# A change to a kernel

A Trainium2 kernel in raw Bass. Each change is traced through the code before it is run; then its result is given, and at the end why.

## The inputs

From the reference program:

~~~python
D_MODEL = 1024
BATCH = 1
SEQ = 512
DEPTH = 2
N_MIXERS = 2
D_FF = 4 * D_MODEL
NORM_EPS = 1e-6
GLA_HEADS = 4
GLA_DK = D_MODEL // 2 // GLA_HEADS
GLA_DV = D_MODEL // GLA_HEADS
GLA_GATE_RANK = 16
GLA_TAU = 16.0
GLA_CHUNK = 64
GLA_IN = 2 * GLA_HEADS * GLA_DK + 2 * D_MODEL + GLA_GATE_RANK
DIFF_HEADS = 8
DIFF_DH = D_MODEL // DIFF_HEADS // 2
DIFF_DV = 2 * DIFF_DH
DIFF_IN = 3 * D_MODEL
ROPE_THETA = 500000.0
ROPE_DIM = DIFF_DH // 4
Q_BLOCK = 128
N_GLA = (DEPTH + 1) // 2
N_DIFF = DEPTH // 2
DEPTH_2 = 1
CHUNK = 64
A_HEADS = 4
A_HEAD_DIM = 128
A_WIDTH = A_HEADS * A_HEAD_DIM
A_KV_RANK = 128
IDX_HEADS = 8
IDX_DIM = 64
TOPK_MAX = 256
B_HEADS = 4
B_KEY_DIM = 128
B_VAL_DIM = 128
B_WIDTH = B_HEADS * B_VAL_DIM
B_FORGET = B_HEADS * B_KEY_DIM
D_MIX = A_WIDTH + B_WIDTH
REL_BUCKETS = 32
REL_MAX_DIST = 256
DEEPNORM_ALPHA = (2.0 * DEPTH_2) ** 0.25
DEEPNORM_BETA = (8.0 * DEPTH_2) ** -0.25
LN_EPS = 1e-5
RMS_EPS = 1e-6
_drawn_inputs = setup_inputs
def setup_inputs(seed=0):
    out = dict(first_inputs(seed))
    for name, value in second_inputs(seed + 1).items():
        if name != "x":
            out[name + "_2"] = value
    return out
def setup_inputs(seed=0):
    import zlib
    import numpy as np
    out = dict(_drawn_inputs(seed))
    spreads = {}
    factors = {'gla_b_a': 4.622,
     'gla_b_r': 8.0,
     'gla_norm_g': 5.562,
     'diff_subln_g': 5.791,
     'w_uk_2': 3.377,
     'kv_norm_g_2': 8.0,
     'rel_bias_2': 8.0,
     'lb_logits_2': 5.344,
     'hgrn_norm_g_2': 5.994,
     'ln_b_2': 2.869}
    for name, (base, spread) in spreads.items():
        noise = np.random.default_rng([zlib.crc32(name.encode()), seed]).standard_normal(out[name].shape)
        drawn = base * np.exp(spread * noise) if base else spread * noise
        out[name] = __import__('jax').numpy.asarray(drawn.astype(out[name].dtype))
    for name, factor in factors.items():
        out[name] = (out[name] * factor).astype(out[name].dtype)
    return out
~~~

## The kernel

This version passes the check below. Parts that the changes do not touch are left out, as marked.

~~~python
import math
from contextlib import ExitStack
import numpy as np
import concourse.bass as bass
from concourse import mybir
F = mybir.dt.float32
R = mybir.dt.float32r
I32 = mybir.dt.int32
U32 = mybir.dt.uint32
ALU = mybir.AluOpType
ACT = mybir.ActivationFunctionType
AX = mybir.AxisListType
P = 128
T = 512
EPS = 1e-6
LN_EPS = 1e-5
LAMBDA_INIT = 0.8 - 0.6 * math.exp(-0.3)
ALPHA = 2.0 ** 0.25
# ... lines 19 to 26 left out
VEC = {"n00": (0, 8), "n01": (8, 8), "n10": (16, 8), "n11": (24, 8), "fin": (32, 8),
       "ada_b": (40, 96), "b_a": (136, 4), "b_r": (140, 8), "gla_g": (148, 2), "sub_g": (150, 1),
       "kv_g": (151, 1), "hg_g": (152, 4), "lb": (156, 8)}
NVEC = 164
CON = {"scan": (0, 512), "lev": (512, 7 * 128), "ident": (1408, 128), "tri": (1536, 128),
       "adm": (1664, 128), "cau": (1792, 128), "freq": (1920, 1)}
NCON = 1921
# ... lines 34 to 44 left out
class Signals:
# ... lines 46 to 49 left out
        self.new, self.sems, self.count, self.table, self.engine, self.order = new, {}, {}, {}, "", 0
# ... lines 51 to 53 left out
        self.engine, self.order = engine, 0
# ... lines 55 to 58 left out
    def done(self, name, *key):
        stage = self.STAGES.get(name.split("_")[0])
        of = f"{stage}_{self.engine}" if stage else name
        self.order += 1
        return self.count_up(of, name, key, 1, self.engine, self.order)
    def landed(self, name, *key):
        return self.count_up("dma_" + name, name, key, 16, "", 0)
# ... lines 66 to 70 left out
    def at(self, name, *key):
        return (name, key) + self.table.get((name, key), ("", 0, "", 0))
# ... lines 73 to 78 left out
    def wait_ge(self, *events):
        if not self.real:
            return
        for name, key, of, value, engine, order in events:
            assert value > 0, (name, key)
            if value <= self.value.get(of, 0) or engine and order <= self.order.get(engine, 0):
                continue
            self.op.wait_ge(self.sig.sem(of), value)
            self.value[of] = value
            if engine:
                self.order[engine] = order
# ... lines 90 to 94 left out
    def take(self, key, *ends):
        i = self.n % len(self.bufs)
        self.n += 1
        self.place[key] = i
        before, self.ends[i] = self.ends.get(i, self.first), ends
        return self.bufs[i], [self.sig.at(*e) for e in before]
    def buf(self, key):
        return self.bufs[self.place.get(key, 0)]
# ... lines 103 to 126 left out
HALF = (slice(0, T // 2), slice(T // 2, T))
# ... lines 128 to 158 left out
ADA_TILES = [(0, 8 * a + j) for j in range(8) for a in (1, 0)] + [(t // 48, t % 48) for t in range(16, 96)]
# ... lines 160 to 172 left out
def build(nc, D, out):
    ctx = ExitStack()
    with ctx:
        sig = Signals(lambda n: ctx.enter_context(nc.semaphore(n)))
        at, done, landed = sig.at, sig.done, sig.landed
        def sb(name, shape, dt=F, c=ctx):
            return c.enter_context(nc.sbuf_tensor("sb_" + name, shape, dt))
        X = sb("X", [P, 8, T])
        Hh, Hl = sb("Hh", [P, 8, T], R), sb("Hl", [P, 8, T], R)
        Oh, Ol = sb("Oh", [P, 8, T], R), sb("Ol", [P, 8, T], R)
        with ExitStack() as place:
            Wh = sb("Wh", [P, 4, 8, 128], R, place)
        sb("three_of_Wh", [P, 3072])
        CB = sb("CB", [P, 1024])
        with ExitStack() as place:
            Wl = sb("Wl", [P, 4, 8, 128], R, place)
        sb("three_of_Wl", [P, 3072])
        con = sb("con", [P, NCON])
        RAW = sb("RAW", [P, 3, 1024])
        vec = sb("vec", [P, NVEC])
        ones = sb("ones", [P, 128])
# ... lines 194 to 199 stand in the diff
        SSQ = sb("SSQ", [P, T])
        RS = sb("RS", [P, T])
        TMA = sb("TMA", [P, 5, T])
        TMD = sb("TMD", [P, 2, T])
        hgs = sb("hgs", [P, 4])
        lst, lmv = sb("lst", [P, 4, 12]), sb("lmv", [P, 4, 4])
        PS = ctx.enter_context(nc.psum_tensor("PS", [P, 8, T], F))
        ada_ctx, gla_ctx, diff_ctx, third_ctx, later_ctx = (ExitStack() for _ in range(5))
        ARW = sb("ARW", [P, 3, 1024], c=ada_ctx)
        with gla_ctx:
            qd, ki, ksT, sct = (sb(n, [P, 2, T], c=gla_ctx) for n in ("qd", "ki", "ksT", "sct"))
            gvT, rg = sb("vT", [P, 2, 4, 256], c=gla_ctx), sb("rg", [P, 2, 2, T], c=gla_ctx)
            GS = sb("S", [P, 7, 256], c=gla_ctx)
            EX = sb("EX", [P, 2, 3, T], c=gla_ctx)
            gdec = sb("dec", [P, 4, 8], c=gla_ctx)
            al = sb("al", [16, T], c=gla_ctx)
            wa2 = sb("wa2", [16, T], c=gla_ctx)
# ... lines 217 to 222 left out
        with diff_ctx:
            dvT = sb("dvT", [P, 3, 4, 128], c=diff_ctx)
            RC, RSn = sb("ropec", [P, T], c=diff_ctx), sb("ropes", [P, T], c=diff_ctx)
            QK = sb("QK", [P, 2, 2, T], c=diff_ctx)
            WK = sb("WK", [P, 16, T], c=diff_ctx)
            dst = sb("st", [P, 8, 8], c=diff_ctx)
            lamb = sb("lamb", [P, 256], c=diff_ctx)
            lam2 = sb("lam2", [P, 8], c=diff_ctx)
            posi = sb("posi", [P, T], I32, c=diff_ctx)
        OV = lambda x, n: x[:, 2 * n:2 * n + 2, :].rearrange("p a (c m) -> p (a c) m", m=128)
# ... lines 233 to 238 stand in the diff
        exf = EX[:].rearrange("p a b t -> p (a b t)")
        AW += [exf[:, 1024 * n:1024 * n + 1024] for n in range(3)] + [GS[:].rearrange("p n v -> p (n v)")[:, 0:1024]]
        ada_ctx.close()
        SEL = sb("SEL", [P, 1152])
        MKP = sb("MK", [P, 1280])
        MK = [MKP[:, 64 * i * (i + 1):64 * (i + 1) * (i + 2)] for i in range(4)]
        cT, ctok = sb("cT", [P, T]), sb("ctok", [P, 4, 128])
        with later_ctx:
            WH, WL = (w + [sb(n, [P, 8, 128], R, later_ctx)[:]] for w, n in ((WH, "W4h"), (WL, "W4l")))
        WH += [Wh[:, 3]] + [OV(Hh, n) for n in range(4)]
        WL += [Wl[:, 3]] + [OV(Hl, n) for n in range(4)]
        K, Q, Bc, SH, vT = (sb(n, [P, 4, T]) for n in ("K2", "Q2", "B2", "SH", "vT2"))
        FB = sb("FB", [P, 6, T])
# ... lines 252 to 256 left out
        scr = nc.dram_tensor("scr", (4, 128, 640), F, kind="Internal").ap()
        XN = lambda i, j, s: TD.buf(("xn", i, s, j // 2))[:, HALF[j % 2]]
        rows_bank = lambda i, f: [PS[:, 1, :], G456.buf(("out", 0, 1)), PS[:, 0, :], PS[:, 7, :], G456.buf(("out", 2, 0)),
                                  TB.buf(("out", 2, 1)), G456.buf(("out", 3, 0)), TB.buf(("out", 3, 1))][2 * i + f]
        bank = lambda b: TB.buf(("turns", b)) if BANK[b] == "turns" else PS[:, BANK[b], :]
        ada_buf = lambda s: s % 11 if s < 16 else (s - 16) % 3
# ... lines 263 to 265 left out
        SCORES = lambda h, i: PS[:, 5:7, 0:256] if (h, i) == (7, 1) else {
# ... lines 267 to 272 left out
        TA = Ring(sig, [TMA[:, i, :] for i in range(5)])
        TD = Ring(sig, [TMD[:, i, :] for i in range(2)], ("cact",))
        TP = Ring(sig, [TMD[:, i, :] for i in range(2)], ("c_t",))
        LAT, LSQ = TMD[:, 0, :], TMD[:, 1, :]
        WA = Ring(sig, [WK[:, i, :] for i in range(13)])
# ... lines 278 to 285 left out
        V = lambda n, j=0, k=1: vec[:, VEC[n][0] + j:VEC[n][0] + j + k]
        C = lambda n: con[:, CON[n][0]:CON[n][0] + CON[n][1]]
        ident = C("ident")
# ... lines 289 to 296 left out
        TOK = [slice(i * 128, (i + 1) * 128) for i in range(4)]
# ... lines 298 to 304 left out
        AB = [(SC[:, 0, :], MOD[:, 0, 0:8], 0, 0), (SC[:, 1, :], MOD[:, 0, 24:32], 0, 1),
# ... lines 306 to 318 left out
        where = {"iq": D["in_iq"], "c": D["in_c"], "qa": D["in_q"], "ga": D["in_ag"], "q": D["in_b"], "f": D["in_b"][4:8],
                 "i": D["in_b"][8:12], "gb": D["in_b"][12:16]}
        PLAN += [(D["in_ik"], 72) if n == "ik" else (where[n][j], 128) for n, j in ORDER_2]
        PLAN += [(D["wo_2"][slot_of(TWO_WO + j) if j < 3 else j], 128) for j in range(8)]
        def sync_program(e):
            def weights(b):
                if b >= BLOCKS:
                    return
                src, m = PLAN[b]
                if b >= FIRST:
                    e.wait_ge(at("w_lo", raw_before(b)))
                e.op.dma_start(RAWS[raw_of(b)][:, 0:8 * m], src).then_inc(*landed(f"raw{raw_of(b)}", b))
            def ada(s):
                if s >= 11:
                    e.wait_ge(at("mod", *ADA_TILES[ada_before(s)]))
                e.op.dma_start(AW[ada_buf(s)], D["ada"][ADA_TILES[s]]).then_inc(*landed(f"ada{ada_buf(s)}", s))
            def slot(b):
                weights(b + 3)
                if b in ADA_AT:
                    ada(ADA_AT[b])
            def bias_table(h):
# ... lines 340 to 346 stand in the diff
                if n == 1:
                    e.op.dma_start(vec[:], D["vec"]).then_inc(*landed("vec"))
            for j in range(8):
                ada(2 * j)
                ada(2 * j + 1)
# ... lines 352 to 358 stand in the diff
            e.op.dma_start(relb[:], D["rel"]).then_inc(*landed("rel"))
            for b in range(FIRST, FIRST + 3):
                weights(b)
            for b in range(FIRST, MLP0):
                slot(b)
            e.wait_ge(at("proj", MLP0 - 1), at("o_lo", GLA_WO, 7))
            e.op.dma_start(posi[:], D["pos"].to_broadcast([P, T])).then_inc(*landed("pos"))
            e.op.dma_start(lamb[:], D["lam"].to_broadcast([P, 256])).then_inc(*landed("lam"))
            for b in range(MLP0, DIFF):
                slot(b)
            e.wait_ge(at("mod", 1, 47))
            e.op.dma_start(hot, D["hot"]).then_inc(*landed("hot"))
# ... lines 371 to 373 left out
            e.op.dma_start(wuk[:], D["w_uk"].rearrange("p (h r) -> p h r", h=4)).then_inc(*landed("wuk"))
            e.op.dma_start(wuv[:], D["w_uv"].rearrange("p (h r) -> p h r", h=4)).then_inc(*landed("wuv"))
            for b in range(MLP1, TWO):
                if MLP1 + 8 <= b < MLP1 + 13:
                    h = b - MLP1 - 8
                    e.wait_ge(at("rel_copy", h))
                    if h < 4:
                        e.op.dma_start(scr[h][:, 0:512], TA.buf(("rel", h))).then_inc(*landed(f"scr{h}", h))
                    else:
                        e.op.dma_start(scr.rearrange("h p n -> p h n")[:, :, 512:640],
                                       four(TA.buf(("rel", h)))).then_inc(*landed(f"scr{h}", h))
                slot(b)
            for n in range(30):
                if n == 4:
                    e.wait_ge(at("ik_row"))
                    e.op.dma_start(ik[64:128, :], ik[0:64, :]).then_inc(*landed("ik"))
# ... lines 390 to 404 left out
            for n, to in enumerate((LNG, LNB)):
                ap = D["ln"]
                e.op.dma_start(to, bass.AP(tensor=ap.tensor, offset=ap.offset + n * 1024,
                                           ap=[[0, 128], [1, 1024]])).then_inc(*landed("ln", n))
            for b in range(TWO_WO + 2, BLOCKS):
                slot(b)
            for i in range(4):
                for f in range(2):
                    fs = slice(f * T, (f + 1) * T)
                    e.wait_ge(at("y", i, f))
                    e.op.dma_start(out[TOK[i], fs], Y[i][:, fs]).then_inc(*landed("out", i, f))
            e.wait_ge(at("out", 3, 1))
        def pe_program(e):
            mm = e.op.matmul
            def open_block(b):
                e.wait_ge(at("w_hi", b))
# ... lines 421 to 425 left out
            def add_k(b, k, rhs, first, last):
# ... lines 427 to 431 left out
                ins = mm(to[0:m, :], WL[si][:, k, 0:m], hi[:, k, :], start=False, stop=last)
                if last:
                    ins.then_inc(*done("proj", b))
            def add_half(b, k, rhs, s):
                hi, lo = rhs
                si, to, ts = slot_of(b), half(b, s), HALF[s]
                mm(to, WH[si][:, k, :], hi[:, k, ts], start=k == 0, stop=False)
                mm(to, WH[si][:, k, :], lo[:, k, ts], start=False, stop=False)
                e.wait_ge(at("w_lo", b))
                ins = mm(to, WL[si][:, k, :], hi[:, k, ts], start=False, stop=k == 7)
                if k == 7 and s:
                    ins.then_inc(*done("proj", b))
                elif k == 7 and b in SPLIT:
                    ins.then_inc(*done("half", b))
# ... lines 446 to 456 left out
            def first_three(b0, i):
# ... lines 458 to 461 left out
                for s in range(2):
                    for k in range(6 if s else 8):
# ... lines 464 to 466 left out
                        e.wait_ge(at("h_lo", i, k, s))
                        for b in three:
                            add_half(b, k, (Hh, Hl), s)
                for b in three:
                    for k in (6, 7):
                        e.wait_ge(at("h_lo", i, k, 1))
# ... lines 473 to 477 left out
            def turned(to, src, n=4):
                for i in range(n):
                    ins = e.op.transpose(to[:, i * 128:(i + 1) * 128], src[:, i * 128:(i + 1) * 128], ident)
                return ins
            def stat_bank(i, s):
                to, free = TB.take(("stat", i, s), ("rstd", i, s))
                e.wait_ge(*free)
            def stat_most(i, s):
                e.wait_ge(at("ssq", i, 6))
                mm(TB.buf(("stat", i, s))[:, HALF[s]], ones[:], SSQ[:, HALF[s]], start=True, stop=False)
            def stat(i, s):
                e.wait_ge(at("sq", i, 7, s))
                mm(TB.buf(("stat", i, s))[:, HALF[s]], ones[:], RS[:, HALF[s]], start=False,
                   stop=True).then_inc(*done("stat", i, s))
            def sum_over_rows(key, src, ready, banks=TB):
                to, free = banks.take(key, ("rows_ln", key))
                e.wait_ge(ready, *free)
                mm(to, ones[:], src, start=True, stop=True).then_inc(*done("rows", key))
# ... lines 496 to 524 stand in the diff
                mm(to, wa2[:, h * 128:(h + 1) * 128], al[:], start=True, stop=True).then_inc(*done("z", h))
            def gla_scores(h):
                b = h % 2
                to, free = TB.take(("gsc", h), ("g_sct", h))
                e.wait_ge(at("evac_d", GLA + 6 * h + 2), at("evac_d", GLA + 6 * h + 3), *free)
                for t in range(4):
                    ts = slice(t * 128, (t + 1) * 128)
                    ins = mm(to[:, ts], ki[:, b, ts], qd[:, b, ts], start=True, stop=True)
                ins.then_inc(*done("g_sc", h))
            def gla_states(h, n0):
                b = h % 2
# ... lines 536 to 538 left out
                for par in range(2):
                    e.wait_ge(*free[par])
                    lo = 64 * par
                    for n in [n for n in ns if n % 2 == par]:
                        w = (n - n0) // 2 * 256
                        ins = mm(to[par][:, w:w + 256], four(ksT[:, b, :])[lo:lo + 64, n // 2, :],
                                 gvT[:, b][lo:lo + 64, n // 2, :], start=True, stop=True)
                    ins.then_inc(*done("g_kv", h, n0, par))
            def gla_out(h):
# ... lines 548 to 553 left out
                for v in range(2):
                    vs = slice(v * 128, (v + 1) * 128)
                    for t in range(4):
                        to = PS[:, 6 + v, t * 128:(t + 1) * 128]
                        mm(to, gvT[:, b, t, vs], sct[:, b, t * 128:(t + 1) * 128], start=True, stop=False)
                        for n in (2 * t, 2 * t + 1):
                            if n > 0:
                                u = 64 * (n % 2)
                                ins = mm(to[:, u:u + 64], GS[:, n - 1, vs], qd[:, b, n * 64:(n + 1) * 64],
                                         start=False, stop=n % 2 == 1)
                ins.then_inc(*done("g_o", h))
            def gla_tick(n):
                for kind, a, step in due(GLA_TASKS, n):
                    if kind == "v":
                        to, free = TB.take(("gv",) + a, ("g_v",) + a)
                        e.wait_ge(at("evac_a", GLA + 6 * a[0] + a[1]), at("con"), *free)
                        turned(to, TA.buf(("gv",) + a)).then_inc(*done("g_vt", *a))
                    elif kind == "ks":
                        to, free = TB.take(("gk", a), ("g_ks", a))
                        e.wait_ge(at("g_kst", a), *free)
                        turned(to, TD.buf(("kst", a))).then_inc(*done("g_kt", a))
# ... lines 575 to 627 left out
            def diff_scores(h, *blocks):
                e.wait_ge(at("d_rope", h, 0), at("d_rope", h, 1))
                for i in blocks:
# ... lines 631 to 637 left out
                    for m in range(2):
                        r = slice(64 * m, 64 * m + 64)
                        ins = mm(SCORES(h, i)[:, m, :], QK[r, b, 0, i * 128:(i + 1) * 128], QK[r, b, 1, 0:L], start=True,
                                 stop=True)
                ins.then_inc(*done("d_sc", h, blocks[-1]))
            def diff_turn(h, *blocks):
# ... lines 644 to 646 left out
                for i in blocks:
                    e.wait_ge(at("d_p", h, i))
                    ins = turned(to[:, 384:] if i == 0 else to, WA.buf(("p1", h, i)), i + 1)
                ins.then_inc(*done("d_pt", h, blocks[0]))
            def diff_weigh(h, i):
# ... lines 652 to 655 left out
                for s in range(i + 1):
                    ins = mm(PS[:, 7, i * 128:(i + 1) * 128], dvT[:, h % 3, s, :], src[:, s * 128:(s + 1) * 128],
# ... lines 658 to 739 left out
            def rel_bias(b):
                h = b - MLP1 - 3
                if 0 <= h <= 4:
                    to, free = TB.take(("rel", h), ("rel_copy", h))
                    e.wait_ge(at("rel_rep"), at("hot"), *free)
                    if h < 4:
                        ins = mm(to, rb[:, h, :], hot[:, 0:512], start=True, stop=True)
                    else:
                        for n in range(4):
                            ins = mm(to[:, n * 128:(n + 1) * 128], rb[:, n, :], hot[:, 512:640], start=True, stop=True)
                    ins.then_inc(*done("rel_pe", h))
            mlp(MLP1, 3, rel_bias)
            def index_scores(i, heads):
                L = 128 * (i + 1)
# ... lines 754 to 759 left out
            def index_step(step):
                if step == 1:
                    to, free = TB.take("iw", ("iwt",))
                    e.wait_ge(at("evac_a", TWO + 4), *free)
                    for i in range(4):
                        ins = e.op.transpose(to[:, i * 8:(i + 1) * 8], FB[64:72, 1, i * 128:(i + 1) * 128],
# ... lines 766 to 768 left out
            def level(h, lv):
# ... lines 770 to 776 left out
                for t in range(4):
                    ts = slice(t * 128, (t + 1) * 128)
                    ins = mm(to[:, ts], left[:, ts], right[:, ts], start=True, stop=True)
                ins.then_inc(*done("r_lev", h, lv))
            def rec_step(h, step):
# ... lines 782 to 795 left out
                elif step == 7:
                    to, free = zip(*(G456.take(("rst", h, par), ("r_copy", h, par)) for par in range(2)))
                    e.wait_ge(at("r_ks", h), at("i_v", h))
                    for par in range(2):
                        e.wait_ge(*free[par])
                        lo = 64 * par
                        for n in [n for n in range(7) if n % 2 == par]:
                            ins = mm(to[par][:, n // 2 * 128:(n // 2 + 1) * 128],
# ... lines 804 to 806 left out
                elif step == 8:
# ... lines 808 to 810 left out
                    for t in range(4):
                        to = PS[:, 7, t * 128:(t + 1) * 128]
                        mm(to, four(vT[:, h, :])[:, t, :], SH[:, h, t * 128:(t + 1) * 128], start=True, stop=False)
                        for n in (2 * t, 2 * t + 1):
                            if n > 0:
# ... lines 816 to 820 left out
                                ins = mm(to[:, u:u + 64], S2[:, n - 1, :], Q[:, h, n * 64:(n + 1) * 64],
# ... lines 822 to 825 left out
            def att_logits(h, *blocks):
                for i in blocks:
                    L = 128 * (i + 1)
# ... lines 829 to 833 left out
                    ins = mm(to[:, 0:L], K[:, h, i * 128:(i + 1) * 128], cT[:, 0:L], start=True, stop=True)
# ... lines 835 to 840 left out
            def att_weigh(h, i):
# ... lines 842 to 846 left out
                for s in range(i + 1):
                    ins = mm(PS[:, 7, i * 128:(i + 1) * 128], ctok[:, s, :],
# ... lines 849 to 917 left out
            def rows_low(i, f, k, last):
                to, (_, wl) = rows_bank(i, f), rows_weights(f, k)
                e.wait_ge(*(at("w_lo", b) for b in range(TWO_WO + 4 * f, TWO_WO + 4 * f + 4)))
                ins = mm(four(to), Oh[:, k, TOK[i]], wl, start=False, stop=last, skip_group_check=True)
# ... lines 922 to 944 left out
        def act_program(e):
            act = e.op.activation
            def w_hi(b):
                if b >= BLOCKS:
                    return
                m = block_size(b)
                e.wait_ge(at(f"raw{raw_of(b)}", b))
                if b > TWO_WO + 3:
                    e.wait_ge(at("proj", TWO_WO - 1))
                elif b == TWO_WO + 3:
                    e.wait_ge(at("r_o", 3))
                elif b == DIFF_WO + 3:
                    e.wait_ge(at("d_sc", 7, 1))
                elif b >= FIRST and b not in THIRD:
                    e.wait_ge(at("proj", SLOT_BEFORE[b]))
                act(WH[slot_of(b)][:, :, 0:m], RAWS[raw_of(b)][:, 0:8 * m].rearrange("p (k m) -> p k m", k=8),
                    ACT.Copy).then_inc(*done("w_hi", b))
# ... lines 962 to 964 left out
            def square(i, j):
                e.wait_ge(at("evac_d", SPLIT[i - 1] - 7 + j))
                if j == 0:
                    e.wait_ge(at("stat", i - 1, 1) if i > 1 else at("stat", 0, 7))
                    act(SSQ[:], X[:, 0, :], ACT.Square).then_inc(*done("sq", i, 0))
# ... lines 970 to 973 left out
            def square_last(i, s):
                e.wait_ge(at("evac_d", SPLIT[i - 1], s), at("h_lo", i - 1, 7, 1) if i > 1 else at("h_lo", 0, 7))
                act(RS[:, HALF[s]], X[:, 7, HALF[s]], ACT.Square).then_inc(*done("sq", i, 7, s))
            def rstd(src, ready, to, key, eps=0):
                e.wait_ge(ready, at("eps"))
                act(to, src, ACT.Ln, scale=1.0 / 1024, bias=epsb[:, eps:eps + 1]).then_inc(*done("rln", *key))
                e.wait_ge(at("rln", *key))
                act(to, to, ACT.Exp, scale=-0.5).then_inc(*done("rstd", *key))
            def rstd_half(i, s):
                rstd(TB.buf(("stat", i, s))[:, HALF[s]], at("stat", i, s), RS[:, HALF[s]], (i, s))
            def rows_rstd(key, to, n, *signal, banks=TB):
                e.wait_ge(at("rows", key))
                act(to, banks.buf(key), ACT.Ln, scale=1.0 / n, bias=epsb[:, 0:1]).then_inc(*done("rows_ln", key))
                e.wait_ge(at("rows_ln", key))
                act(to, to, ACT.Exp, scale=-0.5).then_inc(*done(*signal))
            def h_tile(j):
# ... lines 990 to 999 stand in the diff
            def h_high(i, j, s):
                e.wait_ge(at("xn", i, j, s), at("proj", H_FREE[i]))
                to = Hh[:, j, HALF[s]]
                if i == 4:
                    act(to, X[:, j, HALF[s]], ACT.Copy).then_inc(*done("h_hi", i, j, s))
                else:
                    A, Bc_, layer, which = AB[i]
                    e.wait_ge(at("mod", layer, 24 * which + j))
                    act(to, XN(i, j, s), ACT.Identity, bias=Bc_[:, j:j + 1]).then_inc(*done("h_hi", i, j, s))
            def border(i):
# ... lines 1010 to 1029 left out
            def copied(b, key, *ends, scale=1.0):
                to, free = TA.take(key, *ends)
                e.wait_ge(at("proj", b), *free)
                act(to, bank(b), ACT.Copy, scale=scale).then_inc(*done("evac_a", b))
            def silu_exp(b, key, ends, bias=0.0):
                to, free = TA.take(key, ends)
                e.wait_ge(at("proj", b), *free)
                act(to, bank(b), ACT.Exp, scale=-1.0, bias=bias).then_inc(*done("s_exp", b))
            def silu_inverse(b, key):
                s = TA.buf(key)
                e.wait_ge(at("s_one", b))
                act(s, s, ACT.Ln).then_inc(*done("s_ln", b))
# ... lines 1042 to 1070 stand in the diff
                act(a1, Z(h), ACT.Abs, bias=V("b_a", h)).then_inc(*done("g_abs", h))
                e.wait_ge(at("g_abs", h))
                act(a1, a1, ACT.Exp, scale=-1.0).then_inc(*done("g_e", h))
                e.wait_ge(at("g_e", h))
                act(a1, a1, ACT.Ln, bias=1.0).then_inc(*done("g_ln", h))
            def gates_then(h):
                a1, a2 = TA.buf(("ga1", h)), TD.buf(("ga2", h))
                EB, EN, EK = (EX[:, h % 2, i, :] for i in range(3))
                e.wait_ge(at("g_scan", h))
                if h > 1:
                    e.wait_ge(at("evac_d", GLA + 6 * (h - 2) + 3), at("g_dec", h - 2))
                act(EB, a1, ACT.Exp, scale=1.0 / 16).then_inc(*done("g_eb", h))
                act(EN, a1, ACT.Exp, scale=-1.0 / 16).then_inc(*done("g_en", h))
                e.wait_ge(at("g_td", h))
                act(EK, a2, ACT.Exp, scale=-1.0 / 16).then_inc(*done("g_ek", h))
# ... lines 1086 to 1088 left out
            def gla_tick(n):
                for kind, a, step in due(GLA_TASKS, n):
# ... lines 1091 to 1104 left out
                    elif kind == "head" and step == 3:
                        for v in range(2):
                            to, free = TA.take(("gs", a, v), *([("g_y", a, 1)] if v == 0 else [("o_lo", GLA_WO, 2 * a)]))
                            e.wait_ge(at("g_o", a), *free)
                            act(to, PS[:, 6 + v, :], ACT.Square).then_inc(*done("g_sq", a, v))
# ... lines 1110 to 1113 left out
            def gla_evac(b):
# ... lines 1115 to 1117 left out
                elif j > 3:
# ... lines 1119 to 1121 left out
                    act(rg[:, h % 2, v, :], bank(b), ACT.Identity, bias=V("b_r", 2 * h + v)).then_inc(*done("evac_a", b))
# ... lines 1123 to 1205 left out
            def diff_copy(h, i):
                to, free = WA.take(("pT", h, i), ("d_o", h, i))
                L = 256 if i == 1 else T
# ... lines 1209 to 1282 left out
            def index_relu(i, heads):
                L = 128 * (i + 1)
                for e8 in heads:
                    to, free = IX.take(("ix", i, e8), ("ix_add", i, e8))
                    e.wait_ge(at("ix", i, e8), *free)
                    act(to[:, 0:L], G456.buf(("ix", i, e8))[:, 0:L], ACT.Relu,
                        scale=0.125).then_inc(*done("ix_relu", i, e8))
# ... lines 1290 to 1372 left out
            def two_tick(n):
                for kind, a, step in due(TWO_TASKS, n):
# ... lines 1375 to 1381 left out
                    elif kind == "f":
# ... lines 1383 to 1386 left out
                        act(to, TA.buf(("f", a)), ACT.Ln, scale=oml[:, a:a + 1],
                            bias=lb[:, a:a + 1]).then_inc(*done("f_ln", a))
# ... lines 1389 to 1456 left out
            for i in range(4):
                e.wait_ge(at("ln_mv", i))
                act(lmv[:, i, 2:3], lmv[:, i, 1:2], ACT.Ln, bias=epsb[:, 1:2]).then_inc(*done("rln", 5, i))
                e.wait_ge(at("rln", 5, i))
                act(lmv[:, i, 3:4], lmv[:, i, 2:3], ACT.Exp, scale=-0.5).then_inc(*done("rstd", 5, i))
        def dve_program(e):
            tt, ts, stt = e.op.tensor_tensor, e.op.tensor_scalar, e.op.scalar_tensor_tensor
            def w_lo(b):
                if b >= BLOCKS:
                    return
                m = block_size(b)
                e.wait_ge(at("w_hi", b))
                si = slot_of(b)
                tt(WL[si][:, :, 0:m], RAWS[raw_of(b)][:, 0:8 * m].rearrange("p (k m) -> p k m", k=8),
                   WH[si][:, :, 0:m].bitcast(F), ALU.subtract).then_inc(*done("w_lo", b))
            def ada(s):
                layer, t = ADA_TILES[s]
                w, col = AW[ada_buf(s)], MOD[:, layer, t:t + 1]
                e.wait_ge(at(f"ada{ada_buf(s)}", s), at("cact"))
                e.op.tensor_tensor_reduce(w, w, CB[:], 1.0, V("ada_b", layer * 48 + t), ALU.mult, ALU.add,
                                          col).then_inc(*done("mod", layer, t))
                which, j = divmod(t, 24)
                if j == 15 and s > 16:
                    e.wait_ge(at("mod", layer, t))
                    stt(SC[:, layer * 2 + which, :], MOD[:, layer, t - 7:t + 1], 1.0, V(f"n{layer}{which}", 0, 8), ALU.add,
                        ALU.mult).then_inc(*done("scm", layer, which))
            def w_next(b):
                for n in NEXT_WEIGHTS.get(b, ()):
                    w_lo(n)
            def slot(b):
                w_next(b)
# ... lines 1488 to 1499 stand in the diff
                if i == 4:
                    stt(x, x, V("fin", j), r, ALU.mult, ALU.mult).then_inc(*done("xn", i, j, s))
                    return
                A, Bc_, layer, which = AB[i]
                if j % 2 == 0:
                    to, free = TD.take(("xn", i, s, j // 2), ("h_lo", i, j + 1, s))
                    e.wait_ge(*free)
                e.wait_ge(at("scm", layer, which))
                stt(XN(i, j, s), x, A[:, j:j + 1], r, ALU.mult, ALU.mult).then_inc(*done("xn", i, j, s))
            def h_low(i, j, s):
                to, hi = Hl[:, j, HALF[s]], Hh[:, j, HALF[s]].bitcast(F)
                e.wait_ge(at("h_hi", i, j, s))
                if i == 4:
                    tt(to, X[:, j, HALF[s]], hi, ALU.subtract).then_inc(*done("h_lo", i, j, s))
                else:
                    stt(to, XN(i, j, s), AB[i][1][:, j:j + 1], hi, ALU.add, ALU.subtract).then_inc(*done("h_lo", i, j, s))
# ... lines 1516 to 1528 left out
            def residual(first, b, j):
                layer, t = gate_mod[first]
                e.wait_ge(at("proj", b), at("mod", layer, t + j))
                stt(X[:, j, :], bank(b), gates_of[first][:, j:j + 1], X[:, j, :], ALU.mult,
                    ALU.add).then_inc(*done("evac_d", b))
            def residual_half(first, b, s):
                layer, t = gate_mod[first]
                x = X[:, 7, HALF[s]]
                e.wait_ge(at("proj", b) if s else at("half", b), at("mod", layer, t + 7))
                stt(x, half(b, s), gates_of[first][:, 7:8], x, ALU.mult, ALU.add).then_inc(*done("evac_d", b, s))
            def o_lo(stage, k, src, before=None):
                e.wait_ge(at("o_hi", stage, k))
                tt(Ol[:, k, :], src, Oh[:, k, :].bitcast(F), ALU.subtract).then_inc(*done("o_lo", stage, k))
            def one_more(b, key):
# ... lines 1543 to 1576 stand in the diff
                ts(a2, Z(h), V("b_a", h), 0.0, ALU.add, ALU.min).then_inc(*done("g_min", h))
            def gates_then(h):
                a1, a2 = TA.buf(("ga1", h)), TD.buf(("ga2", h))
                e.wait_ge(at("g_min", h), at("g_ln", h))
                tt(a2, a2, a1, ALU.subtract).then_inc(*done("g_log", h))
                e.wait_ge(at("g_log", h), at("con"))
                e.op.tensor_tensor_scan(a1, C("scan"), a2, 0.0, ALU.mult, ALU.add).then_inc(*done("g_scan", h))
                e.wait_ge(at("g_scan", h))
                tt(chunks(a2), chunks(a1), chunks(a1)[:, :, 63:64].to_broadcast([P, 8, 64]),
                   ALU.subtract).then_inc(*done("g_td", h))
                e.wait_ge(at("g_eb", h))
                e.op.tensor_copy(gdec[:, h, :], chunks(EX[:, h % 2, 0, :])[:, :, 63]).then_inc(*done("g_dec", h))
            def gla_states(h, n0):
                for n in range(n0, min(n0 + 4, 7)):
# ... lines 1591 to 1596 left out
                    else:
                        e.wait_ge(at("g_state", h, n - 1), at("g_dec", h))
                        stt(GS[:, n, :], GS[:, n - 1, :], gdec[:, h, n:n + 1], src, ALU.mult,
                            ALU.add).then_inc(*done("g_state", h, n))
            def gla_norm(h):
# ... lines 1602 to 1605 left out
                for v in range(2):
                    stt(on[v], PS[:, 6 + v, :], V("gla_g", v), s1, ALU.mult, ALU.mult).then_inc(*done("g_x", h, v))
# ... lines 1608 to 1838 left out
            def index_add(i, heads):
                L = 128 * (i + 1)
# ... lines 1841 to 1899 left out
            def att_logits(h, *blocks):
                for i in blocks:
                    L = 128 * (i + 1)
# ... lines 1903 to 2013 left out
        def pool_program(e):
# ... lines 2015 to 2050 left out
            def rec_step(h, step):
# ... lines 2052 to 2059 left out
                elif step == 4:
# ... lines 2061 to 2064 left out
                    tt(chunks(b1), b3, b3[:, :, 63:64].to_broadcast([P, 8, 64]), ALU.subtract).then_inc(*done("r_tl", h))
# ... lines 2066 to 2069 left out
                elif step == 7:
                    d, free = TP.take(("ds", h), ("r_state", h, 6))
                    e.wait_ge(at("r_copy", h, 1), at("r_dec", h), *free)
                    for n in range(1, 7):
# ... lines 2074 to 2078 left out
                        tt(S2[:, n, :], d[:, 0:128], S2[:, n, :], ALU.add).then_inc(*done("r_state", h, n))
# ... lines 2080 to 2092 left out
def shape_constants():
    con = np.zeros((P, NCON), np.float32)
# ... lines 2095 to 2107 left out
    put("freq", np.where(p < 16, np.where(p < 8, -inv[p % 8], inv[p % 8]), 0.0).astype(np.float32)[:, None])
    rel = np.arange(640) - 511
    n = np.abs(rel)
    nf = np.maximum(n, 1).astype(np.float32)
    large = 8 + (np.log(nf / np.float32(8)) / np.float32(math.log(32.0)) * np.float32(8)).astype(np.int32)
    buck = np.where(rel > 0, 16, 0) + np.where(n < 8, n, np.minimum(large, 15))
    hot = (np.arange(32)[:, None] == buck[None, :]).astype(np.float32)
    return con, hot
def tiles(w, cols=128):
    w = np.ascontiguousarray(w)
    n = w.shape[1] // cols
    return np.ascontiguousarray(w.reshape(8, P, n, cols).transpose(2, 1, 0, 3)).reshape(n, P, 8 * cols)
def layout(i):
    col = lambda v: np.ascontiguousarray(v).reshape(-1, P).T
    a = {k: np.asarray(v) for k, v in i.items()}
    con, hot = shape_constants()
    parts = [a["norm_g"][0, 0], a["norm_g"][0, 1], a["norm_g"][1, 0], a["norm_g"][1, 1], a["final_g"],
             a["ada_b"], a["gla_b_a"], a["gla_b_r"], a["gla_norm_g"], a["diff_subln_g"], a["kv_norm_g_2"],
             a["hgrn_norm_g_2"], a["lb_logits_2"]]
    d = {"con": con, "hot": hot, "vec": np.ascontiguousarray(np.concatenate([col(v) for v in parts], axis=1))}
# ... lines 2128 to 2134 stand in the diff
    d["w_a2"] = np.ascontiguousarray(a["gla_w_a2"][0])
    d["gla_wo"] = tiles(a["gla_w_o"][0])
    for l in range(2):
        d[f"w1_{l}"] = tiles(a["mlp_w1"][l])
        d[f"w2_{l}"] = np.concatenate([tiles(a["mlp_w2"][l][r * 1024:(r + 1) * 1024]) for r in range(4)])
    d["diff_in"] = tiles(a["diff_w_in"][0])
    d["diff_wo"] = tiles(a["diff_w_o"][0])
    d["lam"] = np.ascontiguousarray(a["diff_lambda"][0].reshape(1, 256))
    w = a["w_in_2"][0]
    d["in_q"] = tiles(w[:, 0:512])
# ... lines 2145 to 2149 left out
    d["w_uk"] = np.ascontiguousarray(a["w_uk_2"][0].transpose(1, 0, 2)).reshape(P, 512)
    d["w_uv"] = np.ascontiguousarray(a["w_uv_2"][0].transpose(1, 0, 2)).reshape(P, 512)
    d["rel"] = np.ascontiguousarray(a["rel_bias_2"])
    d["wo_2"] = tiles(a["w_o_2"][0])
    d["ln"] = np.concatenate([a["ln_g_2"], a["ln_b_2"]])
    return d
def kernel(**inputs):
# ... lines 2157 to 2160 left out
    D = {k: nc.dram_tensor(k, v.shape, mybir.dt.from_np(v.dtype), kind="ExternalInput").ap() for k, v in arrays.items()}
# ... lines 2162 to 2165 left out
~~~

## The check

Each version is built for the chip and then run in the instruction-level simulator with its race detector on. The run must end, and the outputs must be finite and agree with the reference within bounds. A version can fail by a data race, a semaphore race, a deadlock, NaN or inf, wrong values, a read of memory that it has not written, or a refusal by the build. The simulator fills memory that was never written with NaN and refuses most reads of bytes that still belong to an earlier tile.

## Change 1, to the kernel above

~~~diff
--- before.py
+++ after.py
@@ -194,6 +194,7 @@
         MOD = sb("MOD", [P, 2, 48])
         SC = sb("SC", [P, 4, 8])
         nbr = sb("nbr", [P, 8])
+        c8 = sb("c8", [P, 2, 8])
         epsb = sb("epsb", [P, 2])
         relb = sb("relb", [32, 4])
         rb = sb("rb", [32, 4, 128])
@@ -233,6 +234,7 @@
         WH = [Wh[:, n] for n in range(3)] + [OV(Oh, n) for n in range(4)] + [W3h[:], W5h[:]]
         WL = [Wl[:, n] for n in range(3)] + [OV(Ol, n) for n in range(4)] + [W3l[:], W5l[:]]
         CPS = PS[:, 0:2, :].rearrange("p a t -> p (a t)")
+        MV = lambda s: PS[:, 5 if s < 2 else 1, s % 2:s % 2 + 1]
         flat = lambda x: x.rearrange("p a t -> p (a t)")
         RAWS = [RAW[:, n, :] for n in range(3)] + [flat(x[:]) for x in (qd, ki, ksT, sct)]
         AW = [ARW[:, n, :] for n in range(3)] + [flat(x) for n in range(2) for x in (gvT[:, n], rg[:, n])]
@@ -340,7 +342,8 @@
                 ap = scr[h]
                 skew = bass.AP(tensor=ap.tensor, offset=ap.offset + 127, ap=[[639, 128], [1, 512]])
                 e.op.dma_start(TBIAS[h], skew).then_inc(*landed(f"bias{h}", h))
-            e.op.dma_start(CB[0:1, :], D["c"]).then_inc(*landed("c"))
+            e.op.dma_start(c8[:, 0, :], D["c8"]).then_inc(*landed("c"))
+            e.op.dma_start(RS[:, 0:128], D["con"][:, CON["ident"][0]:CON["ident"][0] + 128]).then_inc(*landed("eye"))
             xT = D["xT"].rearrange("(c p) t -> p c t", p=P)
             for n in range(4):
                 e.op.dma_start(X[:, 2 * n:2 * n + 2, :], xT[:, 2 * n:2 * n + 2, :]).then_inc(*landed(f"x{n}", n))
@@ -352,7 +355,9 @@
                 if j == 0:
                     weights(1)
                     weights(0)
-                if j < 5:
+                elif j == 1:
+                    weights(2)
+                if 0 < j < 5:
                     weights(j + 2)
             e.op.dma_start(wa2[:], D["w_a2"]).then_inc(*landed("wa2"))
             e.op.dma_start(con[:], D["con"]).then_inc(*landed("con"))
@@ -496,29 +501,39 @@
             def busy(n):
                 for _ in range(n):
                     mm(PS[:, 6, 0:128], ones[:], ones[:], start=True, stop=True)
+            def mod_first(s):
+                e.wait_ge(at(f"ada{ada_buf(s)}", s), at("c_silu"))
+                for k in range(8):
+                    ins = mm(MV(s), AW[ada_buf(s)][:, k * 128:(k + 1) * 128], c8[:, 0, k:k + 1], start=k == 0, stop=k == 7)
+                ins.then_inc(*done("mv", s))
             e.wait_ge(at("one"))
             busy(8)
-            e.wait_ge(at("c"))
+            e.wait_ge(at("c_diag"))
             for n in range(2):
-                ins = mm(PS[:, n, :], ones[0:1, :], CB[0:1, n * T:(n + 1) * T], start=True, stop=True)
+                ins = mm(PS[:, n, :], ones[:], TMD[:, n, :], start=True, stop=True)
             ins.then_inc(*done("c_row"))
-            busy(8)
             for j in range(8):
                 e.wait_ge(at("sq", 0, j))
                 mm(PS[:, 7, :], ones[:], TA.buf(("sq", 0, j)), start=j == 0, stop=j == 7).then_inc(*done("stat", 0, j))
-            busy(16)
+            mod_first(0)
+            mod_first(1)
+            e.wait_ge(at("cact"))
+            mod_first(2)
+            busy(2)
             for j in range(8):
                 e.wait_ge(at("h_lo", 0, j))
                 for b in (0, 1, 2, 6, 3, 4, 5):
                     if b < j + 2 or b == 2 and j == 0:
                         if j == 0:
+                            if b == 2:
+                                mod_first(3)
                             open_block(b)
                         add_k(b, j, (Hh, Hl), j == 0, j == 7)
                 if 0 < j < 5:
                     open_block(j + 2)
                     for k in range(j + 1):
                         add_k(j + 2, k, (Hh, Hl), k == 0, False)
-                busy({0: 10, 1: 4}.get(j, 0))
+                busy({0: 4, 1: 4}.get(j, 0))
             def gla_gates(h):
                 to, free = TB.take(("z", h), ("g_min", h)) if h else (Z(0), [at("rstd", 0)])
                 e.wait_ge(at("wa2"), at("evac_a", 0), *free)
@@ -990,10 +1005,13 @@
                 A, Bc_, layer, which = AB[0]
                 src = TD.buf(("xn", 0, j))
                 e.wait_ge(at("mod", 0, j))
-                act(A[:, j:j + 1], MOD[:, 0, 8 + j:9 + j], ACT.Identity, scale=V("n00", j),
-                    bias=V("n00", j)).then_inc(*done("sca", j))
+                if j > 1:
+                    act(A[:, j:j + 1], MOD[:, 0, 8 + j:9 + j], ACT.Identity, scale=V("n00", j),
+                        bias=V("n00", j)).then_inc(*done("sca", j))
                 e.wait_ge(at("sca", j), at("xn", 0, j))
                 act(Hh[:, j, :], src, ACT.Identity, scale=A[:, j:j + 1], bias=Bc_[:, j:j + 1]).then_inc(*done("h_hi", 0, j))
+                if j < 2:
+                    return
                 to, free = TA.take(("hf", 0, j), ("h_lo", 0, j))
                 e.wait_ge(*free)
                 act(to, src, ACT.Identity, scale=A[:, j:j + 1], bias=Bc_[:, j:j + 1]).then_inc(*done("h_f", 0, j))
@@ -1042,29 +1060,30 @@
                 e.wait_ge(at("s_ln", b))
                 act(s, s, ACT.Exp, scale=-1.0).then_inc(*done("s_inv", b))
             e.op.preload_act_table_set("natural_log_exp_and_others")
-            e.wait_ge(at("vec"))
-            cs = TMD[:].rearrange("p a t -> p (a t)")
+            cs = c8[:, 1, :]
             def square_first(j):
                 to, free = TA.take(("sq", 0, j), ("stat", 0, j))
                 e.wait_ge(at(f"x{j // 2}", j // 2), *free)
                 act(to, X[:, j, :], ACT.Square).then_inc(*done("sq", 0, j))
-            e.wait_ge(at("c_row"))
-            act(cs, CPS, ACT.Exp, scale=-1.0).then_inc(*done("c_exp"))
-            square_first(0)
-            square_first(1)
+            e.wait_ge(at("c"))
+            act(cs, c8[:, 0, :], ACT.Exp, scale=-1.0).then_inc(*done("c_exp"))
             e.wait_ge(at("c_one"))
             act(cs, cs, ACT.Ln).then_inc(*done("c_ln"))
             e.wait_ge(at("c_ln"))
             act(cs, cs, ACT.Exp, scale=-1.0).then_inc(*done("c_inv"))
-            for j in range(2, 8):
+            for j in range(8):
                 square_first(j)
+            e.wait_ge(at("c_diag"))
+            rstd(PS[:, 7, :], at("stat", 0, 7), RS[:], (0,))
             w_hi(1)
             w_hi(0)
-            rstd(PS[:, 7, :], at("stat", 0, 7), RS[:], (0,))
+            e.wait_ge(at("vec"))
             for j in range(8):
                 h_tile(j)
-                if j < 5:
-                    w_hi(j + 2)
+                if j == 0:
+                    w_hi(2)
+                if j < 4:
+                    w_hi(j + 3)
             def gates_first(h):
                 a1, free = TA.take(("ga1", h), ("g_en", h), ("g_td", h))
                 e.wait_ge(at("z", h), *free)
@@ -1488,12 +1507,14 @@
                 if b in ADA_AT:
                     ada(ADA_AT[b])
             def x_norm_first(j):
-                to, free = TD.take(("xn", 0, j), ("h_f", 0, j))
+                to, free = TD.take(("xn", 0, j), ("h_f", 0, j), ("h_hi", 0, j))
                 e.wait_ge(at("rstd", 0), *free)
                 tt(to, X[:, j, :], RS[:], ALU.mult).then_inc(*done("xn", 0, j))
             def h_low_first(j):
                 e.wait_ge(at("h_f", 0, j))
-                tt(Hl[:, j, :], TA.buf(("hf", 0, j)), Hh[:, j, :].bitcast(F), ALU.subtract).then_inc(*done("h_lo", 0, j))
+                if j < 2:
+                    e.wait_ge(at("h_hi", 0, j))
+                tt(Hl[:, j, :], TA.buf(("hf", 0, j)) if j > 1 else SSQ[:], Hh[:, j, :].bitcast(F), ALU.subtract).then_inc(*done("h_lo", 0, j))
             def x_norm(i, j, s):
                 x, r = X[:, j, HALF[s]], RS[:, HALF[s]]
                 e.wait_ge(at("rstd", i, s))
@@ -1543,34 +1564,61 @@
                 s = TA.buf(key)
                 e.wait_ge(at("s_exp", b))
                 ts(s, s, 1e18, 1.0, ALU.min, ALU.add).then_inc(*done("s_one", b))
-            cs = TMD[:].rearrange("p a t -> p (a t)")
+            def mod_first(s):
+                layer, t = ADA_TILES[s]
+                e.wait_ge(at("mv", s), at("vec"))
+                ts(MOD[:, layer, t:t + 1], MV(s), V("ada_b", t), None, ALU.add).then_inc(*done("mod", layer, t))
+            def h_first(j):
+                A, Bc_, layer, which = AB[0]
+                e.wait_ge(at("mod", 0, j))
+                ts(A[:, j:j + 1], MOD[:, 0, 8 + j:9 + j], 1.0, V("n00", j), ALU.add, ALU.mult).then_inc(*done("sca", j))
+                e.wait_ge(at("sca", j), at("xn", 0, j))
+                if j:
+                    e.wait_ge(at("h_lo", 0, j - 1))
+                ts(SSQ[:], TD.buf(("xn", 0, j)), A[:, j:j + 1], Bc_[:, j:j + 1], ALU.mult, ALU.add).then_inc(*done("h_f", 0, j))
+            cs = c8[:, 1, :]
             e.op.memset(ones[:], 1.0).then_inc(*done("one"))
+            e.op.memset(epsb[:, 0:1], EPS)
+            e.op.memset(epsb[:, 1:2], LN_EPS / ALPHA ** 2).then_inc(*done("eps"))
             e.wait_ge(at("c_exp"))
             ts(cs, cs, 1e18, 1.0, ALU.min, ALU.add).then_inc(*done("c_one"))
             e.wait_ge(at("c_inv"))
-            tt(CB[:], CPS, cs, ALU.mult).then_inc(*done("cact"))
+            tt(c8[:, 0, :], c8[:, 0, :], cs, ALU.mult).then_inc(*done("c_silu"))
+            e.wait_ge(at("c_silu"), at("eye"))
+            tt(TMD[:].rearrange("p a (c q) -> p (a c) q", q=128), RS[:, 0:128].unsqueeze(1).to_broadcast([P, 8, 128]),
+               c8[:, 0, :].unsqueeze(2).to_broadcast([P, 8, 128]), ALU.mult).then_inc(*done("c_diag"))
+            e.wait_ge(at("c_row"))
+            e.op.tensor_copy(CB[:], CPS).then_inc(*done("cact"))
             e.wait_ge(at("vec"))
             ts(nbr[:], V("b_r", 0, 8), -1.0, None, ALU.mult).then_inc(*done("nbr"))
-            e.op.memset(epsb[:, 0:1], EPS)
-            e.op.memset(epsb[:, 1:2], LN_EPS / ALPHA ** 2).then_inc(*done("eps"))
-            ada(0)
-            ada(1)
+            x_norm_first(0)
+            x_norm_first(1)
+            mod_first(0)
+            mod_first(1)
+            h_first(0)
+            h_low_first(0)
             w_lo(1)
             w_lo(0)
-            ada(2)
-            ada(3)
-            x_norm_first(0)
-            x_norm_first(1)
-            for j in range(8):
-                if j < 6:
-                    ada(2 * j + 4)
+            x_norm_first(2)
+            mod_first(2)
+            w_lo(2)
+            mod_first(3)
+            h_first(1)
+            h_low_first(1)
+            w_lo(3)
+            x_norm_first(3)
+            ada(4)
+            ada(5)
+            for j in range(2, 8):
+                if j < 7:
+                    ada(2 * j + 2)
                 h_low_first(j)
                 if j < 6:
                     x_norm_first(j + 2)
                 if j < 5:
                     w_lo(j + 2)
-                if j < 6:
-                    ada(2 * j + 5)
+                if j < 7:
+                    ada(2 * j + 3)
             def gates_first(h):
                 a2, free = TD.take(("ga2", h), ("g_ek", h))
                 e.wait_ge(at("g_abs", h), *free)
@@ -2128,7 +2176,10 @@
     d["xT"] = np.ascontiguousarray(a["x"][0].T)
     d["pos"] = np.ascontiguousarray(a["positions"])
     d["ada"] = np.ascontiguousarray(a["ada_w"].transpose(0, 2, 1)).reshape(2, 48, P, 1024)
-    d["c"] = np.ascontiguousarray(a["c"])
+    for j in range(2):
+        for t in (8 + j, j):
+            d["ada"][0, t] = d["ada"][0, t].reshape(P, 8, P).transpose(2, 1, 0).reshape(P, 1024)
+    d["c8"] = np.ascontiguousarray(a["c"].reshape(8, P).T)
     g = a["gla_w_in"][0]
     d["gla_in"] = tiles(g[:, :3072])
     d["w_a"] = tiles(g[:, 3072:], 16)[0]
~~~

### Trace

1. The hunks in order.
- SBUF: `c8` [P,2,8] is new, 64 bytes a partition.
- PSUM: `MV(s)` is column s%2 of bank 5 (s<2) or bank 1 (s=2,3).
- Sync: `c8[:,0,:]` is loaded as "c". The identity goes into `RS[:,0:128]` as "eye". weights(2) moves to j=1.
- PE: `mod_first` does eight one-column matmuls. `c_row` now reads `TMD`. mod_first(0), (1), (2) follow the stat matmuls, and (3) sits inside the j=0 block loop.
- ACT: tiles 0 and 1 lose `sca` and `h_f`. SiLU runs on `c8`. `rstd` waits `c_diag`. w_hi is reordered.
- DVE: `mod_first`, `h_first`, `c_diag` and a copy to `CB` are added. `SSQ` holds the full h for j<2.
- Host: ada tiles 8, 0, 9, 1 are transposed, and `c8` replaces `c`.

2. Does the host layout match the matmul? Tile t starts as [out 128, in 1024]. `reshape(P, 8, P).transpose(2, 1, 0)` gives [p, k, out]. The stationary slice k*128:(k+1)*128 is [p, out] and the moving operand is c8[p,k] = c[k*128+p]. The sum over p and k is the row dot product. `ADA_TILES` begins (0,8),(0,0),(0,9),(0,1), exactly the four transposed tiles. This holds.

3. Is `CB` still silu(c) in every row? `c_diag` writes TMD[p, c*128+q] = eye[p,q]*c8[p,c]. All-ones matmuls over each 512-column half give c8[q,c] at column c*128+q, which is c in its natural order. The copy waits `c_row` and fills all 1024 columns. The first `ada` that uses it comes later on DVE and waits `cact`. This holds.

4. Who owns `RS` and `TMD`? "eye" lands in RS, DVE reads it for `c_diag`, and ACT waits `c_diag` before its rstd writes RS. PE reads TMD, then `c_row` leads to `cact`, the first release event of TD. x_norm_first(0) waits it. Both are ordered.

5. TD and SSQ by hand. j=0 takes slot 0 and j=1 slot 1. j=2 waits `h_f`(0) and `h_hi`(0), covering the DVE and the ACT reader. SSQ is written by h_first(0), read by h_low_first(0), then rewritten by h_first(1) after `h_lo`(0,0). Tiles 2 to 7 use TA as before. The formula (MOD+1)*norm equals the former norm*MOD+norm. This closes.

6. Trip counts. ACT: w_hi(1), w_hi(0), then at j=0 w_hi(2) and w_hi(3), at j=1 4, at j=2 5, at j=3 6. DVE: w_lo 1, 0, 2, 3, then 4, 5, 6 at j=2, 3, 4. ada: 4, 5, then 6,7 at j=2 up to 14,15 at j=6. All sixteen first tiles are covered, four of them through PE.

7. Is there a cycle? PE mod_first(2) waits `cact`, which DVE gives after `c_row`, already issued by PE. DVE h_first(0) needs `mv` 0 and 1, both ahead of PE's `h_lo` wait. DVE mod_first(3) needs PE to pass blocks 0 and 1 at k=0, which need w_lo 0 and 1, earlier on DVE. x_norm_first(3) needs ACT h_tile(1), which needs `sca`(1), earlier on DVE. No cycle appears.

8. Two engines now increment under `sca` and `h_f`: DVE for j<2, ACT for j>1. `done` separates engines only when the prefix is in `STAGES`. That table is left out, so sharing one semaphore can be neither shown nor excluded. The doubt stays open without deciding anything.

9. Bank 5. PE issues mod_first(0), which ends `ins.then_inc(*done("mv", s))`, and immediately mod_first(1), which writes column 1 of the same bank. DVE does `e.wait_ge(at("mv", s), at("vec"))` with s=0 and then reads column 0. Its earlier waits reach `stat`(0,7), which precedes both mod_first calls on PE. Does anything hold DVE until `mv` 1, or PE until `mod`(0,8)? mod_first(1) waits only ada1 and `c_silu`. Nothing orders DVE's read against those eight writes on the same 128 partitions.

10. Do different columns excuse it? The Trainium skill's PSUM page says that a TensorE write and a VectorE read of one bank and quadrant at once raise a collision even at disjoint columns, and that guarding must be by bank. The kernel follows the stricter rule elsewhere: for Z(h), read by both ACT and DVE, DVE's gates_first waits `g_abs` before reading, though two reads carry no data dependency. So the bytes differ but the bank is unguarded.

11. Bank 1. mod_first(2) signals `mv` 2. PE then waits `h_lo`(0,0), opens blocks 0 and 1, and runs mod_first(3) into column 1 of bank 1. On DVE the order is h_low_first(0), w_lo(1), w_lo(0), x_norm_first(2), mod_first(2), so everything PE needs comes before DVE's read of column 0. That read is unordered with PE's eight writes, and here the two are close in time: one [P,512] multiply on DVE against a few matmuls on PE. This is the same fault, with a likelier overlap.

12. Blocks taking these banks afterwards: `BANK` is left out. Bank 5 is read before `h_lo`(0,0), which every block waits for. Bank 1 is read by mod_first(3) before `h_lo`(0,1), which protects blocks opened at j=1 or later. Whether block 2 is elsewhere cannot be seen.

13. Weighing. Values, layouts, ring releases and progress hold on the printed lines. The visible defect is the pair of shared banks in `MV`: DVE reads one column while PE may write its neighbour, with no semaphore between them. It is met in the prologue, and bank 5 is exposed first. The shared `sca` and `h_f` names are a lesser, unresolved risk. The forecast is a PSUM bank conflict reported as a data race; it would pass only if the detector separates columns within a bank or sees no overlap.

Verdict before the run: it fails with a data race (chance of passing: 42 in 100).

### Result

The version failed with a data race.

~~~text
PsumBankConflict: PSUM bank conflict (core 0): DVE READ(PS) and the earlier PE WRITE(PS) both use PSUM bank 5, partitions 0-31, and nothing orders them: the earlier instruction is PE instruction #34 and engine DVE is only synchronized with PE instructions through #26.
Prior Instruction I-771 :  PE Matmult out=[dt.float32@PS_set+2561:[[4096, 128], [1, 1]]] in=[dt.float32@sb_c8_set+7:[[16, 128], [1, 1]], dt.float32@sb_ARW_set+1920:[[3072, 128], [1, 128]]] start_tensor_calc=False stop_tensor_calc=True tile_size=(128, 128) tile_position=(0, 0)  update:S[mv]++1
Current Instruction I-10563 : DVE TensorScalarPtr wait:S[mv]>=1 out=[dt.float32@sb_MOD_set+8:[[96, 128], [1, 1]]] in=[dt.float32@PS_set+2560:[[4096, 128], [1, 1]], dt.float32@sb_vec_set+48:[[164, 128], [1, 1]]] op0=AluOpType.add reverse0=False op1=AluOpType.bypass reverse1=False apply_transpose=False is_tensor_scalar_addr=False is_scalar_tensor_tensor=False is_tensor_tensor_scan=False negate_second_output=False  update:S[mod]++1
~~~

## Trying a fix

Steps 9 and 10 found it. PE #34, I-771, ends `mod_first(1)` at PS+2561; DVE I-10563 reads PS+2560 after `S[mv]>=1`, synchronized only through #26. The repair must count the bank's last writer, also for step 11's bank 1: `mv` 1 and `mv` 3.

~~~diff
--- before.py
+++ after.py
@@ -1567,5 +1567,5 @@
             def mod_first(s):
                 layer, t = ADA_TILES[s]
-                e.wait_ge(at("mv", s), at("vec"))
+                e.wait_ge(at("mv", s | 1), at("vec"))
                 ts(MOD[:, layer, t:t + 1], MV(s), V("ada_b", t), None, ALU.add).then_inc(*done("mod", layer, t))
             def h_first(j):
~~~

Both reads of bank 5 now follow PE's eighth matmul of `mod_first(1)`, and both reads of bank 1 follow `mod_first(3)`. The later wait closes no cycle: before `mod_first(3)` PE needs `h_lo`(0,0) and `w_lo` 1 and 0, all earlier on DVE. The left-out `BANK` could put block 2 in bank 1, and `sca` or `h_f` could share a count between ACT and DVE. These unseen parts are the remaining risk; passing is more likely. Chance of passing: 77 in 100.

The patched version deadlocked.

~~~text
DeadlockException: Deadlock detected!
simulate(): machine quiescent with 14 timeline(s) still parked — deadlock:
  Core 0: DVE waits for ACT, ACT waits for DVE.
  Core 0: DVE is stuck at I-10568 (TensorScalarPtr, kernel.py:1578): sca (Sem167) is 1 and must be >= 7. ACT I-8450 (Activation, kernel.py:1009) would add 1, but comes 6 instructions after I-8439, where ACT is stuck; 6 more instructions would add to it.
  Core 0: ACT is stuck at I-8439 (Activation, kernel.py:1012): sca (Sem167) is 1 and must be >= 7. DVE I-10581 (TensorScalarPtr, kernel.py:1574) would add 1, 
~~~

### A second try, on top of the first

The first cause is borne out: the bank conflict is no longer reported. A second fault now shows, the one step 8 left open. The message, cut at its end, has ACT and DVE both adding to `sca` (Sem167). ACT signals j=2 to 7 and is counted first, values 1 to 6; DVE's `done("sca", 0)` thus gets 7. DVE's first signal makes the count 1, then DVE at I-10568 and ACT at I-8439 both wait for 7, while ACT's six increments lie behind its wait. The change's `h_first` brought this in. `h_f` has the same split, so its events need separating too. `scm` and `h_lo` are signalled on DVE, in printed lines of a kernel that passed; fresh keys under them keep one engine per count without a new semaphore.

~~~diff
--- before.py
+++ after.py
@@ -1009,5 +1009,5 @@
                     act(A[:, j:j + 1], MOD[:, 0, 8 + j:9 + j], ACT.Identity, scale=V("n00", j),
                         bias=V("n00", j)).then_inc(*done("sca", j))
-                e.wait_ge(at("sca", j), at("xn", 0, j))
+                e.wait_ge(at("sca", j) if j > 1 else at("scm", "first", j), at("xn", 0, j))
                 act(Hh[:, j, :], src, ACT.Identity, scale=A[:, j:j + 1], bias=Bc_[:, j:j + 1]).then_inc(*done("h_hi", 0, j))
                 if j < 2:
@@ -1508,9 +1508,9 @@
                     ada(ADA_AT[b])
             def x_norm_first(j):
-                to, free = TD.take(("xn", 0, j), ("h_f", 0, j), ("h_hi", 0, j))
+                to, free = TD.take(("xn", 0, j), ("h_f", 0, j) if j > 1 else ("h_lo", "first", j), ("h_hi", 0, j))
                 e.wait_ge(at("rstd", 0), *free)
                 tt(to, X[:, j, :], RS[:], ALU.mult).then_inc(*done("xn", 0, j))
             def h_low_first(j):
-                e.wait_ge(at("h_f", 0, j))
+                e.wait_ge(at("h_f", 0, j) if j > 1 else at("h_lo", "first", j))
                 if j < 2:
                     e.wait_ge(at("h_hi", 0, j))
@@ -1572,9 +1572,9 @@
                 A, Bc_, layer, which = AB[0]
                 e.wait_ge(at("mod", 0, j))
-                ts(A[:, j:j + 1], MOD[:, 0, 8 + j:9 + j], 1.0, V("n00", j), ALU.add, ALU.mult).then_inc(*done("sca", j))
-                e.wait_ge(at("sca", j), at("xn", 0, j))
+                ts(A[:, j:j + 1], MOD[:, 0, 8 + j:9 + j], 1.0, V("n00", j), ALU.add, ALU.mult).then_inc(*done("scm", "first", j))
+                e.wait_ge(at("scm", "first", j), at("xn", 0, j))
                 if j:
                     e.wait_ge(at("h_lo", 0, j - 1))
-                ts(SSQ[:], TD.buf(("xn", 0, j)), A[:, j:j + 1], Bc_[:, j:j + 1], ALU.mult, ALU.add).then_inc(*done("h_f", 0, j))
+                ts(SSQ[:], TD.buf(("xn", 0, j)), A[:, j:j + 1], Bc_[:, j:j + 1], ALU.mult, ALU.add).then_inc(*done("h_lo", "first", j))
             cs = c8[:, 1, :]
             e.op.memset(ones[:], 1.0).then_inc(*done("one"))
~~~

ACT alone now counts `sca` for tiles 2 to 7, and tiles 0 and 1 use DVE counts, so both waits can be met in program order. The ring's release of tiles 0 and 1 follows the renamed event. No semaphore or storage is added, and later `scm` and `h_lo` counts come from the same table. Left-out users of `BANK`, or another fault behind the deadlock, remain possible, but passing is more likely. Chance of passing: 80 in 100.

The patched version passed the check.

The run confirms that the two edits together pass; the patched version was not run on a chip. They cure both faults. DVE's read of `mv` 0 no longer overlaps `mod_first(1)`, and its read of `mv` 2 now waits behind PE's blocks 0 and 1 at k=0. The rest of the change stays. That `h_f` shared a count too rests on the left-out `STAGES`; no run tested that rename alone.

## Why change 1 failed

The Trainium skill's PSUM page gives the first rule: two engines must not access one bank and quadrant at once, even at disjoint columns. Before the change these four results came from DVE's `tensor_tensor_reduce` in SBUF, with no PSUM read. A chip would be exposed: it does not stall, raises `PSUM_COLLISION` and can return wrong data when the accesses overlap.

The second rule: a wait for at least a count stands for its event only if no increment it did not count can come in place of one it counted. Such an increment is safe when it is ordered after the wait or after the counted ones. Nor may a counted increment depend on the wait itself. Two engines may share a name where other waits give that order. Here nothing did: the wait for 7 counted ACT's six increments, and they lay behind ACT's own wait for the same value. Before the change ACT alone signalled `sca` and `h_f`.

The trace in hindsight. The forecast of a data race was right, and by the right cause: step 9 decided it, with step 10 supplying the bank rule. The eight unordered matmuls of step 9 are #27 to #34 in the message's count. The result settles the closing doubt of step 13: the checker does not separate columns within a bank between two engines. No run reported step 11's bank 1 pair; the patched version orders it by `mv` 3. Its "likelier overlap" is a guess.

Step 8 left open what turned out to be a second fault, and called it undecided: `sca` was one count for ACT and DVE, and it deadlocked once the first fault was gone. So step 7's "No cycle appears" did not hold for the counts, only for the order of the events, and step 13's claim that progress holds falls with it. Whether `h_f` shared a count as well was not shown. Step 12 rests on the left-out `BANK`; the patched version passed with those banks as they are.

To carry over. When small matmul results are packed into columns of one PSUM bank, check that each PE write to that bank is ordered before or after the read, either by the reader's wait or by a wait on PE, and not just the write of the read's own column. When a change moves some signals of a name to another engine, check that each count still has one engine, or that waits order the increments of the two engines as they were counted.
